# A change to a kernel

A Trainium2 kernel in raw Bass. Each change is traced through the code before it is run; then its result is given, and at the end why.

## The inputs

From the reference program:

~~~python
D_MODEL = 1024
BATCH = 1
SEQ = 512
DEPTH = 1
N_MIXERS = 2
N_ATTN_LAYERS = (DEPTH + N_MIXERS - 1) // N_MIXERS
N_FOURIER_LAYERS = DEPTH // N_MIXERS
N_DIFF_HEADS = 8
DIFF_HEAD_DIM = D_MODEL // N_DIFF_HEADS // 2
DIFF_V_DIM = 2 * DIFF_HEAD_DIM
Q_BLOCK = 128
N_FOURIER_GROUPS = 4
FOURIER_GROUP_DIM = D_MODEL // N_FOURIER_GROUPS
N_EXPERT_GROUPS = 4
EXPERTS_PER_GROUP = 4
N_EXPERTS = N_EXPERT_GROUPS * EXPERTS_PER_GROUP
EXPERT_TOP_K = 2
D_EXPERT = D_MODEL // 2
N_ADA = 6
ADA_INIT_SCALE = 0.5
EPS = 1e-6
DEPTH_2 = 2
N_ATTN_HEADS = 8
HEAD_DIM = D_MODEL // 16
ATTN_DIM = N_ATTN_HEADS * HEAD_DIM
FORGET_BIAS_MEAN = 3.0
POOL_WINDOWS = (2, 4, 8, 16)
N_POOL_GROUPS = len(POOL_WINDOWS)
POOL_GROUP_DIM = D_MODEL // 8
POOL_DIM = N_POOL_GROUPS * POOL_GROUP_DIM
EVEN_IN_DIM = 3 * ATTN_DIM + N_ATTN_HEADS + POOL_DIM
EVEN_MIX_DIM = ATTN_DIM + POOL_DIM
CONV_DIM = D_MODEL
CONV_WIDTH = 31
D_FF = 2816
FFN_CONV_WIDTH = 3
N_EVEN = (DEPTH_2 + 1) // 2
def setup_inputs(seed=0):
    out = dict(first_inputs(seed))
    for name, value in second_inputs(seed + 1).items():
        if name != "x":
            out[name + "_2"] = value
    return out
def setup_inputs(seed=0):
    import zlib
    import numpy as np
    out = dict(_drawn_inputs(seed))
    spreads = {}
    factors = {'norm_mix': 5.969,
     'norm_ffn': 4.306,
     'attn_lam_q1': 200.0,
     'attn_lam_k1': 53.16,
     'attn_lam_q2': 8.0,
     'attn_lam_k2': 8.0,
     'attn_subln': 6.316,
     'router_group_b': 8.0,
     'router_expert_b': 8.0,
     'even_q_norm_g_2': 6.118,
     'even_k_norm_g_2': 4.964,
     'odd_dw_b_2': 3.254,
     'odd_ln_b_2': 6.627,
     'ffn_conv_b_2': 3.172}
    for name, (base, spread) in spreads.items():
        noise = np.random.default_rng([zlib.crc32(name.encode()), seed]).standard_normal(out[name].shape)
        drawn = base * np.exp(spread * noise) if base else spread * noise
        out[name] = __import__('jax').numpy.asarray(drawn.astype(out[name].dtype))
    for name, factor in factors.items():
        out[name] = (out[name] * factor).astype(out[name].dtype)
    return out
~~~

## The kernel

This version passes the check below. Parts that the changes do not touch are left out, as marked.

~~~python
from contextlib import ExitStack
import concourse.bass as bass
from concourse import mybir
F32 = mybir.dt.float32
F32R = mybir.dt.float32r
I32 = mybir.dt.int32
U32 = mybir.dt.uint32
ALU = mybir.AluOpType
ACT = mybir.ActivationFunctionType
AX = mybir.AxisListType
P = 128
T = 512
NT = T // P
D = 1024
KC = D // P
H = 8
DH = 64
NE = 16
NG = 4
FE = 512
FEC = FE // P
FF = 2816
FC = FF // P
WIN = (2, 4, 8, 16)
TAPS = 31
SLOTS = 4
AHEAD = 2
RING = 12
PARTS_M = 6
AHEAD_M = 4
# ... lines 31 to 36 stand in the diff
A_GROUPS = 32 // SLOTS
STREAM_B = 180
POOL_TAPS = 9
PE_TAPS = 6
DVE_TAPS = TAPS - POOL_TAPS - PE_TAPS
LAST_MORE = 10
LAM_INIT = 0.2
Q2, K2, U2, OUT2 = 4, 5, 6, 16
GSTEPS = NT * H
SPREAD_AFTER = {15: 4, 16: 5, 18: 6, 19: 7}
OUT_BANKS = (3, 5, 1, 7, 3, 5, 1, 7)
OUT_EARLY = {22: ((0, 4), (1, 4)), 23: ((0, 5), (1, 5)), 24: ((0, 0), (1, 0), (2, 4)), 25: ((0, 1), (1, 1), (2, 5)),
             26: ((2, 0), (2, 1), (0, 6), (1, 6)), 27: ((2, 6), (0, 2), (1, 2), (2, 2)),
             28: ((3, 4), (3, 5), (3, 0), (3, 1)), 29: ((0, 7), (1, 7), (2, 7), (3, 6)), 30: ((3, 2), (3, 7))}
class Cols:
    def __init__(self, widths):
        self.at, self.n = {}, 0
        for name, w in widths:
            self.at[name] = (self.n, w)
            self.n += w
    def __getitem__(self, name):
        a, w = self.at[name]
        return slice(a, a + w)
CONST = Cols([("eps", 1), ("eps2", 1), ("one", 1), ("pick", NT * P), ("ident", P), ("upto", P), ("before", P), ("dist", 2 * T - P), ("causal", P),
              ("iota", P), ("slope", H), ("pri", NG), ("tok", NT),
              ("invcount", NG * 16), ("pair", P)])
PARAM = Cols([("ada_b", 6 * KC), ("norm_mix", KC), ("norm_ffn", KC), ("norm_final", KC),
              ("subln", 1), ("lam", 4), ("router_b", NG + NE), ("even_norm", KC), ("b_f", H),
# ... lines 65 to 71 left out
        self.before = before
# ... lines 73 to 110 left out
        loaded, before = self.loaded[c % RING]
# ... lines 112 to 124 left out
def build(nc, a, out):
    ctx = ExitStack()
    with ctx:
# ... lines 128 to 141 left out
        tmp = sb("tmp", [P, 4, T])
# ... lines 143 to 148 left out
        at_p = tmp
# ... lines 150 to 172 left out
        with ExitStack() as st:
# ... lines 174 to 182 left out
            hd_bias = sb("hd_bias", [P, 2, 2 * T - P], stack=st)
        with ExitStack() as st:
# ... lines 185 to 189 left out
            win_tmp = sb("win_tmp", [P, 16 + T], stack=st)
# ... lines 191 to 207 left out
        with ExitStack() as st:
# ... lines 209 to 214 left out
            prod = sb("prod", [P, 4, T], stack=st)
# ... lines 216 to 219 left out
        with ExitStack() as st:
# ... lines 221 to 243 left out
            lg = sb("lg", [P, NT, NG + NE], stack=st)
            r44 = sb("r44", [P, 8, NT, 4], stack=st)
            r16 = sb("r16", [P, 3, NT, NE], stack=st)
            pos = sb("pos", [P, 2, NT], stack=st)
            gates = sb("gates", [P, 2, NT], stack=st)
            gate_parts = sb("gate_parts", [P, 2, 2 * NT], F32R, stack=st)
            numbers = sb("numbers", [P, 2, 2, NT], stack=st)
            slot_table = sb("slot_table", [P, NE, FIELDS], stack=st)
            slot_gate = sb("slot_gate", [P, NE], stack=st)
            slot_rows_f = sb("slot_rows_f", [P, 2, NE], stack=st)
            slot_rows = sb("slot_rows", [P, 2, NE], U32, stack=st)
            slot_src, slot_dst = slot_rows[:, 0], slot_rows[:, 1]
            shift_read, shift_rows = e_x[1], e_y[1]
            std_of = tmp[:, 0].rearrange("p (t c) -> p t c", t=NT)
            router_c = e_y0[:, 10 * (NG + NE):11 * (NG + NE)]
            r_tok = e_y0[:, 12 * (NG + NE):12 * (NG + NE) + NT]
            gain_diag = [(e_silu, e_hid)[k // 4][:, k % 4 * P:(k % 4 + 1) * P] for k in range(KC)]
            wr_part = e_y0[:, 0:KC * (NG + NE)].rearrange("p (k n) -> p k n", k=KC)
            wr_sum = e_y0[:, KC * (NG + NE):(KC + 1) * (NG + NE)]
        h_dram = nc.dram_tensor("h_dram", (T, D), F32, kind="Internal").ap()
        s_dram = nc.dram_tensor("s_dram", (1, D), F32, kind="Internal").ap()
        y_dram = nc.dram_tensor("y_dram", (2 * T, D), F32, kind="Internal").ap()
        c_dram = nc.dram_tensor("c_dram", (H, T), F32, kind="Internal").ap()
        ps = ctx.enter_context(nc.psum_tensor("ps", [P, 8, T], F32))
        SSQ, RB = 7, 6
        def o_bank(h):
            return SSQ if h < 5 or h == H - 1 else h - 5
        def s_bank(g):
# ... lines 272 to 277 stand in the diff
            return g // 8, g % 2, g % 8 // 2
        def turned_at(t):
            return (0, 2, 4, 0)[t]
        R_AT = 2 * P
        LAM_AT = T - 2
        STEPS = NT * H
        CARRY = STEPS - 6
        V_MM = 2 * NT - 1
        EARLY = CONST["pick"].stop
        LATE_STEPS = 20
        def C(name, i=0, w=None):
            s = CONST[name]
            return const[:, s] if w is None else const[:, s.start + i:s.start + i + w]
        def PR(name, i=0, w=None):
            s = PARAM[name]
            return param[:, s] if w is None else param[:, s.start + i:s.start + i + w]
        def PR_at(name, i, per=1, off=0):
            s = PARAM[name]
            at = i * per + (s.start + off)
            return param[:, at:at + 1] if isinstance(i, int) else param[:, bass.ds(at, 1)]
        sa = Stream(sem, "a", a["w_a"], raw, w_hi, w_lo)
        def sems(names):
            return [sem(n) for n in names.split()]
        in_const, in_x, in_x1, in_param, in_c = sems("in_const in_x in_x1 in_param in_c")
        in_ada = [sem(f"in_ada{f}") for f in range(KC)]
        in_late = [sem(f"in_late{s}") for s in range(SLOTS)]
        sb_ = Stream(sem, "b", a["w_b"], raw, w_hi, w_lo, in_late, 16 * KC)
        fetched = [sem(f"fetched{s}") for s in range(2)]
# ... lines 306 to 312 left out
        x_new, sq_done, sq_free = sems("x_new sq_done sq_free")
# ... lines 314 to 352 left out
        def _(sp):
# ... lines 354 to 434 left out
            for n, m in enumerate(LAST_FIRST):
                sp.wait_ge(x_new, 6 * KC + n + 1)
# ... lines 437 to 439 left out
        def _(act):
            norm = [0]
            def rms_square(n, j, k, ready=None, src=x, sem=x_new):
# ... lines 443 to 446 left out
                act.wait_ge(sq_free, KC * n + j + 1)
                act.activation(tmp[:, j % 4], src[:, k], ACT.Square).then_inc(sq_done, 1)
            def squares_of_both(ready):
                for j, k in enumerate(LAST_FIRST):
                    act.wait_ge(x_new, ready + j + 1)
                    act.wait_ge(sq_free, KC * 2 + max(4, 2 * j - 2))
                    act.activation(tmp[:, j % 4], x[:, k], ACT.Square).then_inc(sq_done, 1)
            def sqrt_table():
                act.activation(scrap[:, 0:1], ones[:, 0:1], ACT.Sqrt)
            def rms_squares(n, ready=None, src=x, order=range(KC), sem=x_new):
                for j, k in enumerate(order):
                    rms_square(n, j, k, ready, src, sem)
            def gained_hi(k, f, ready):
                act.wait_ge(x_new, ready + k + 1)
# ... lines 461 to 471 left out
            def rms_std(n):
                act.wait_ge(sq_free, 4 + KC * (n + 1))
                act.activation(std, ps[:, sum_bank(n), 0:P], ACT.Sqrt, bias=C("eps"), scale=1.0 / D).then_inc(std_done, 1)
            def hi_parts(at, bias=None, after={}):
                for k in range(KC):
                    act.wait_ge(t_done, at + k + 1)
                    if bias is None:
                        ins = act.activation(h_hi[:, k], tmp[:, k % 4], ACT.Copy)
                    else:
                        ins = act.activation(h_hi[:, k], tmp[:, k % 4], ACT.Identity, bias=bias(k))
# ... lines 482 to 490 left out
            for k in range(KC):
                if k == KC // 2:
                    act.wait_ge(in_x1, 16)
                act.wait_ge(sq_free, k + 1)
                act.activation(tmp[:, k % 4], x[:, k], ACT.Square).then_inc(sq_done, 1)
# ... lines 496 to 498 left out
            for k in range(KC):
                act.wait_ge(t_done, k + 1)
                act.activation(h_hi[:, k], tmp[:, k % 4], ACT.Identity, bias=mod[:, k:k + 1]).then_inc(hhi_done, 1)
                sa.split_hi(act, 0, k + 1)
            def stage_bias(h):
                if h >= 2:
                    act.wait_ge(s_free, NT * (h - 1))
                act.activation(hd_bias[:, h % 2], C("dist"), ACT.Copy, scale=C("slope", h, 1)).then_inc(hd_ready, 1)
# ... lines 507 to 520 left out
            def evict_qk(c, bank):
                h, key = (c - KC) // 2, c % 2
                sa.multiplied(act, 0, c)
                act.activation(hd_qk[:, h % 2, key], ps[:, bank], ACT.Copy, scale=1.0 if key else DH ** -0.5)\
# ... lines 525 to 557 left out
            evict_qk(KC + 2, SSQ)
# ... lines 559 to 561 left out
            for g in range(STEPS):
# ... lines 563 to 568 left out
                if g < CARRY and g % 2:
                    evict_qk(KC + 3 + g // 2, SSQ)
# ... lines 571 to 663 left out
            act.activation(rms_t[:, 1], ps[:, SSQ, 0:P], ACT.Sqrt, bias=C("eps"), scale=1.0 / D).then_inc(std_done, 1)
            act.sem_inc(sq_done, KC)
# ... lines 666 to 677 left out
            def square_qk(i, key):
                bank = 5 if key else 3 if i else SSQ
# ... lines 680 to 682 left out
                act.activation(sq2[:, key], ps[:, bank], ACT.Square).then_inc(b_sq, 1)
            def ln_qk(i, key):
                act.wait_ge(b_ms, 2 * i + key + 1)
                bank = SSQ if i else 2 + key
                act.activation(sq2[:, key], ps[:, bank], ACT.Ln, bias=C("eps")).then_inc(b_ln, 1)
# ... lines 688 to 693 left out
            def pooled_hi(g):
                act.wait_ge(pool_mm, g + 1)
                act.activation(a_hi[:, NG + g], ps[:, SSQ], ACT.Copy, scale=PR("pool_scale", g, 1)).then_inc(hhi_done, 1)
# ... lines 697 to 699 left out
            def g_exps(g):
                n = (head_step(g)[2] + 1) * P
                act.wait_ge(g_nm, g + 1)
                act.activation(tmp[:, g % 4, 0:n], tmp[:, g % 4, 0:n], ACT.Exp, bias=at_nm[:, g % 2, 0:1],
# ... lines 704 to 767 left out
            def ffn_act(f, n, t_at, i0, c0):
                rms_std(n)
                sb_.split_hi(act, i0, c0 + AHEAD)
                def up(it, first):
                    for c in range(SLOTS):
                        p, val = c // 2, c % 2
                        if c or not first:
# ... lines 775 to 777 left out
                        act.activation(tmp[:, c], ps[:, c], ACT.Identity,
                                       scale=PR_at("ffn_w", it, 6, 3 * p + (f * 2 + val) * 3 * FC + 2),
                                       bias=PR_at("ffn_b", it, 2, p + (f * 2 + val) * FC)).then_inc(tap0, 1)
                        if val:
                            act.wait_ge(conv_done, it * 4 + (f * 2 * FC + 4 + c))
                            act.activation(tmp[:, c - 1], tmp[:, c - 1], ACT.Silu).then_inc(silu2, 1)
                            act.wait_ge(gv_done, it * 2 + (f * FC + p + 1))
                            at = slice(p, p + 1) if first else bass.ds(it * 2 + p, 1)
                            act.activation(gv_hi[:, at], tmp[:, c:c + 1], ACT.Copy).then_inc(ghi_done, 1)
# ... lines 787 to 801 left out
            def conv_act(it, first):
                for c in range(SLOTS):
                    if c or not first:
                        sb_.split_hi(act, it + 22, 2 + c + AHEAD)
                    if c % 2:
# ... lines 807 to 813 left out
                                           scale=PR_at("dw_w", it, 2 * TAPS, p * TAPS + POOL_TAPS + j))\
                               .then_inc(diag_done, 1)
                        act.wait_ge(glu_done, it * 2 + (2 + p + 1))
                        act.activation(part[:, p], glu[:, p, 0:T], ACT.Copy,
                                       scale=PR_at("dw_w", it, 2 * TAPS, p * TAPS)).then_inc(prod_done, 1)
                        for j in range(1, POOL_TAPS):
                            n = p * (POOL_TAPS - 1) + j - 1
                            act.wait_ge(part_step, it * (2 * POOL_TAPS - 2) + (n + 1))
                            act.activation(prod[:, n % 4], glu[:, p, j:j + T], ACT.Copy,
                                           scale=PR_at("dw_w", it, 2 * TAPS, p * TAPS + j)).then_inc(prod_done, 1)
            for j in range(LAST_MORE):
                act.activation(diag_last[:, j], C("ident"), ACT.Copy,
                               scale=PR("dw_w", (KC - 1) * TAPS + POOL_TAPS + PE_TAPS + j, 1)).then_inc(diag_more, 1)
            conv_act(0, True)
            with act.Fori(1, KC // 2) as it:
                conv_act(it, False)
            rms_squares(7, ready=0, src=conv, sem=centred)
            rms_std(7)
            sb_.split_hi(act, 26, 2 + AHEAD)
            for k in range(KC):
                act.wait_ge(t_done, 5 * KC + k + 1)
                act.activation(act_out[:, k], tmp[:, k % 4], ACT.Silu, bias=PR("ln_b", k, 1)).then_inc(ln_silu, 1)
                act.wait_ge(ln_silu, k + 1)
                act.activation(c_hi[:, k], act_out[:, k], ACT.Copy).then_inc(hhi_done, 1)
            split_and_square(sb_, 26, 2, KC, 8, 5 * KC, 1, gain=1)
            ffn_act(1, 8, 6 * KC, 28, 2)
        @block.tensor
        def _(pe):
# ... lines 842 to 852 stand in the diff
                                     skip_group_check=True)
                last.then_inc(rb_done, 1)
            def unread(n):
                for _ in range(n):
                    pe.matmul(ps[:, 2], C("ident"), const[:, 0:T], start=True, stop=True, skip_group_check=True)
            def rms_sums(n, src=None, first=0):
                for k in range(first, KC):
                    if k == KC - 1 and n != MEAN:
                        unread(1)
                    rms_sum(n, k, src)
                if n != MEAN:
                    unread(2)
                pe.wait_ge(rstd_done, n + 1)
                spread(rstd, RB)
                unread(4)
            def parts_made(k, at):
                pe.wait_ge(hlo_done, at + k + 1)
            def product(dst, w, k, first, last, src_hi=None, src_lo=None):
                hi, lo = w
                a_hi = h_hi[:, k] if src_hi is None else src_hi
                a_lo = h_lo[:, k] if src_lo is None else src_lo
                pe.matmul(dst, hi, a_hi, start=first, stop=False, skip_group_check=True)
                pe.matmul(dst, hi, a_lo, start=False, stop=False, skip_group_check=True)
                return pe.matmul(dst, lo, a_hi, start=False, stop=last, skip_group_check=True)
            def two_products(i, c, banks, at=None, stream=sb_, between=None, src=None):
                stream.ready(pe, i, c + 1)
                for k in range(KC):
                    if between is not None:
                        between(k)
                    if at is not None and at(k) is not None:
                        parts_made(k, at(k))
# ... lines 884 to 888 left out
            def product_t(dst, w, k, t, first, last):
                hi, lo = w
                tok = slice(t * P, (t + 1) * P)
                pe.matmul(dst, h_hi[:, k, tok], hi, start=first, stop=False, skip_group_check=True)
# ... lines 893 to 895 left out
            pe.sem_inc(sq_free, 4)
            pe.wait_ge(ones_done, 1)
            for k in range(KC):
                rms_sum(0, k)
# ... lines 900 to 911 left out
            def qk_part(c, bank, half):
# ... lines 913 to 916 left out
                for k in range(KC // 2 * half, KC // 2 * (half + 1)):
                    last = product(ps[:, bank], sa.parts(c, k), k, k == 0, k == KC - 1)
# ... lines 919 to 948 left out
            def turn_o(h):
                if h == 0:
                    pe.wait_ge(acc_free, 2 * H)
                elif h < 5 or h == H - 1:
# ... lines 953 to 989 left out
            qk_part(KC + 2, SSQ, 0)
            scores(0)
            scores(1)
            qk_part(KC + 2, SSQ, 1)
            turn(0)
            for g in range(STEPS):
                if g <= CARRY:
                    scores(g + 2)
                elif g + 3 < STEPS:
                    scores(g + 3)
                if g < CARRY:
                    qk_part(KC + 3 + g // 2, SSQ, g % 2)
                if g + 1 < STEPS:
                    turn(g + 1)
                values(g)
                if CARRY <= g < STEPS - 1:
                    turn_o(g - CARRY)
                if g == CARRY:
                    scores(g + 3)
                if g >= CARRY + 2:
                    first_outputs(g - CARRY - 2)
            turn_o(H - 3)
            turn_o(H - 2)
            first_outputs(4)
            turn_o(H - 1)
            for k in range(5, KC):
                first_outputs(k)
            pe.wait_ge(o_copied, STEPS - 1)
            for m in range(2, KC):
                sa.ready(pe, 6, m)
                if m >= 4:
                    pe.wait_ge(x_new, m - 1)
                for k in range(KC):
                    last = product(ps[:, p_bank(m)], sa.parts(m, k), k, k == 0, k == KC - 1)
                    if m == 2 and k == 0:
                        pe.wait_ge(wr_step, 2)
                        pe.matmul(ps[:, 0, 0:NG + NE], ones[:], wr_sum, start=True, stop=True, skip_group_check=True)\
                            .then_inc(bias_mm, 1)
                    if m == 4 and k == 3:
                        pe.wait_ge(in_param, 48)
                        pe.wait_ge(wr_step, 4)
                        pe.wait_ge(gain_diag_done, KC)
# ... lines 1032 to 1047 stand in the diff
                turn_scaled(k, 2)
            pe.wait_ge(std_done, 2)
            pe.matmul(ps[:, SSQ, R_AT:R_AT + NT], std, C("pick").rearrange("p (t c) -> p t c", t=NT)[:, :, 0], start=True,
                      stop=True, skip_group_check=True).then_inc(rb_done, 1)
            for k in range(KC // 2, KC):
                turn_scaled(k, 2)
            pe.wait_ge(shift_done, 1)
            def add_shift(t):
                pe.wait_ge(std_split, t + 1)
                for b in range(2):
                    last = pe.matmul(ps[:, turned_at(t) + b], std_of[:, t], shift_rows[:, b * T:(b + 1) * T], start=False,
                                     stop=True, skip_group_check=True)
                last.then_inc(h_turned, 1)
            add_shift(0)
            add_shift(1)
            pe.wait_ge(h_tok_done, 1)
            for k in range(KC // 2):
                turn_scaled(k, 3)
            pe.wait_ge(route_sel, 3)
            pe.matmul(ps[:, RB, 0:NT * NE], C("before"), r16[:, 0], start=True, stop=False, skip_group_check=True)
            for d in range(1, NT + 1):
                last = pe.matmul(ps[:, RB, d * NE:(NT + 1) * NE], ones[:], r16[:, 0, 0:NT + 1 - d], start=False,
                                 stop=(d == NT), skip_group_check=True)
            last.then_inc(router_mm, 1)
            add_shift(2)
            for k in range(KC // 2, KC):
                turn_scaled(k, 3)
            add_shift(3)
            def slots_of(made):
                pe.wait_ge(onehot_done, made)
                for b in range(2 * NT):
                    last = pe.matmul(ps[:, SSQ, 0:NE * FIELDS], onehot[:, b // NT, b % NT],
# ... lines 1080 to 1101 left out
            def expert_in(base, c0, bank, second_half=None):
                for b in range(4):
# ... lines 1104 to 1106 left out
                    for j in range(2):
                        hi, lo = sm.parts(c0 + b, j, FE)
                        k = 2 * b + j
                        pe.matmul(ps[:, bank], e_hi[:, k], hi, start=(k == 0), stop=False, skip_group_check=True)
                        pe.matmul(ps[:, bank], e_lo[:, k], hi, start=False, stop=False, skip_group_check=True)
                        last = pe.matmul(ps[:, bank], e_hi[:, k], lo, start=False, stop=(k == KC - 1), skip_group_check=True)
# ... lines 1113 to 1175 left out
            pe.wait_ge(x_new, KC + 2)
            for j, k in enumerate(LAST_FIRST):
                pe.wait_ge(sq_done, 2 * KC + j + 1)
                sum_of(tmp[:, j % 4], 0, j == 0, j == KC - 1)
                sum_of(tmp[:, j % 4], P, False, j == KC - 1, gain_sq[:, k])
# ... lines 1181 to 1197 left out
            def in_part(c, bank, k0, k1):
                for k in range(k0, k1):
                    last = product(ps[:, bank], sb_.parts(c, k), k, k == 0, k == KC - 1)
                if k1 == KC:
                    last.then_inc(sb_.used, 1)
            def q_part(i, k0, k1):
                if k0 == 0:
# ... lines 1205 to 1207 left out
                    elif i:
                        pe.wait_ge(qk_new, 2 * i - 1)
                in_part(Q2 + 3 * i, 3 if i else SSQ, k0, k1)
            def k_part(i, k0, k1):
                if k0 == 0:
# ... lines 1213 to 1215 left out
                    else:
                        pe.wait_ge(x_new, 3 * KC)
# ... lines 1218 to 1226 left out
            def mean_square(i, key):
# ... lines 1228 to 1230 left out
                elif i >= 2:
                    pe.wait_ge(hlo_done, 3 * KC + i - 1)
                elif i == 1:
                    pe.wait_ge(qk_new, 1)
                bank = SSQ if i else 2 + key
                pe.matmul(ps[:, bank], C("pair"), sq2[:, key], start=True, stop=True, skip_group_check=True).then_inc(b_ms, 1)
# ... lines 1237 to 1242 left out
            def running_sum():
                pe.wait_ge(f_step, 4)
                first = True
                for t in range(NT):
                    for j in range(t + 1):
                        last = pe.matmul(ps[:, RB, (NT + t) * H:(NT + t + 1) * H], C("upto") if j == t else ones[:],
                                         fl[:, 4, j * H:(j + 1) * H], start=first, stop=(j == t), skip_group_check=True)
                        first = False
# ... lines 1251 to 1260 left out
            def pooled(g):
# ... lines 1262 to 1266 left out
                pe.matmul(ps[:, SSQ], w_pool[:, g], win[:, g, 16:], start=True, stop=True, skip_group_check=True)\
# ... lines 1268 to 1283 left out
            def g_turn(g):
# ... lines 1285 to 1287 left out
                for k in range(head_step(g)[2] + 1):
                    last = pe.transpose(ps[:, 4, k * P:(k + 1) * P], tmp[:, g % 4, k * P:(k + 1) * P], C("ident"))
# ... lines 1290 to 1301 left out
            def out_part(m, k, last_k=False):
                if m not in began:
                    sb_.ready(pe, 0, OUT2 + m)
                    if m >= 4:
                        pe.wait_ge(x_new, 3 * KC + m - 4 + 1)
                    elif m == 3:
                        pe.wait_ge(hlo_done, 3 * KC + NG)
                    elif m == 2:
# ... lines 1310 to 1335 left out
            g_turn(0)
            for g in range(GSTEPS):
                i, t = g // 8, g % 8
                more = i + 1 < H // 2
                if g % 2 == 0 and g + 2 < GSTEPS:
                    g_scores(g // 2 + 1)
                if g == 26:
                    pooled(3)
                if more:
                    if t < 2:
                        k_part(i + 1, 4 * t, 4 * t + 4)
                    elif t < 6:
                        u_part(i + 1, 2 * t - 4, 2 * t - 2)
                    elif i + 2 < H // 2:
                        q_part(i + 2, 4 * t - 24, 4 * t - 20)
                    if t in (1, 2):
                        mean_square(i + 1, t - 1)
                    if t == 7:
                        pooled(i)
                for m, k in OUT_EARLY[g] if g in OUT_EARLY else ():
                    out_part(m, k)
                if g % 2:
                    g_values(g // 2)
                if g + 1 < GSTEPS:
                    g_turn(g + 1)
            for m in range(4):
                out_part(m, 3, True)
# ... lines 1363 to 1370 stand in the diff
                    sb_.ready(pe, i, c0 + m)
                    pe.wait_ge(x_new, x_at + m - 1)
# ... lines 1373 to 1384 stand in the diff
                def up(it, c):
                    sb_.ready(pe, it + i0, c0 + c)
                    pe.wait_ge(conv_done, it * 4 + (f * 2 * FC + c + 1))
                    for k in range(KC):
                        last = product(ps[:, c], sb_.parts(c0 + c, k), k, k == 0, k == KC - 1)
                    last.then_inc(sb_.used, 1)
                pe.wait_ge(conv_done, f * 2 * FC + 2)
                pe.wait_ge(x_new, (3 if f == 0 else 5) * KC + KC - 1)
                two_products(i0, c0, 0, lambda k: h_at, between=statistics)
                for c in range(2, SLOTS):
                    up(0, c)
                with pe.Fori(1, 2 * FC // SLOTS) as it:
                    for c in range(SLOTS):
                        up(it, c)
                i1 = i0 + 2 * FC // SLOTS
                for half in range(2):
                    if half:
                        pe.wait_ge(conv_done, 4 + (f + 1) * 2 * FC)
                    for c in range(2):
                        if not half:
                            sb_.ready(pe, i1, c0 + c)
                            pe.wait_ge(glo_done, 2 + f * FC + c + 1)
                        for m in range(KC // 2 * (1 - half), KC // 2 * (2 - half)):
                            last = product(ps[:, m], sb_.parts(c0 + c, m), None, c == 0, False, gv_hi[:, c], gv_lo[:, c])
                        if half:
                            last.then_inc(sb_.used, 1)
                pe.wait_ge(glo_done, 2 + (f + 1) * FC)
                def down(i, c, k, first, last_k):
                    sb_.ready(pe, i, c)
                    for m in LAST_FIRST:
                        last = product(ps[:, m], sb_.parts(c, m), None, first, last_k, gv_hi[:, k], gv_lo[:, k])
# ... lines 1416 to 1426 left out
            pe.wait_ge(x_new, 4 * KC + 2)
            rms_sums(5)
            pe.wait_ge(x_new, 5 * KC)
            def taps(q, p):
                pe.wait_ge(glu_done, q + 3)
                pe.wait_ge(diag_done, (q + 1) * PE_TAPS)
                pe.wait_ge(sq_done, q + (MEAN * KC - 1))
# ... lines 1434 to 1436 left out
                for j in range(PE_TAPS + more):
                    by = diag[:, p, j] if j < PE_TAPS else diag_last[:, j - PE_TAPS]
                    last = pe.matmul(ps[:, 4 + p], by, glu[:, p, POOL_TAPS + j:POOL_TAPS + j + T],
                                     start=(j == 0), stop=(j == PE_TAPS + more - 1), skip_group_check=True)
                last.then_inc(pe_taps, 1)
            def chunk_pair(it, first):
                if first:
                    two_products(22, 2, 0, lambda k: 4 * KC + NG)
                for c in range(2 if first else 0, SLOTS):
# ... lines 1446 to 1450 left out
                    if c == 0 and not first:
# ... lines 1452 to 1459 left out
            for k in range(KC - 2):
                rms_sum(MEAN, k, conv)
            rms_sums(MEAN, src=conv, first=KC - 2)
# ... lines 1463 to 1466 left out
        def _(dve):
            def rms_spread(n, mean=False):
                if mean:
                    dve.wait_ge(sq_free, 4 + KC * (n + 1))
                    dve.tensor_scalar(rstd, ps[:, SSQ, 0:P], 1.0 / D, None, ALU.mult).then_inc(rstd_done, 1)
# ... lines 1472 to 1474 left out
            def normalise(h_at, gain, bias=None, after={}):
                def chunk(k):
                    dve.scalar_tensor_tensor(out=tmp[:, k % 4], in0=x[:, k], scalar=gain(k), in1=ps[:, RB],
                                             op0=ALU.mult, op1=ALU.mult).then_inc(t_done, 1)
                def lo(k):
                    dve.wait_ge(hhi_done, h_at + k + 1)
                    if bias is None:
                        ins = dve.tensor_tensor(h_lo[:, k], tmp[:, k % 4], h_hi[:, k].bitcast(F32), ALU.subtract)
                    else:
                        ins = dve.scalar_tensor_tensor(out=h_lo[:, k], in0=tmp[:, k % 4], scalar=bias(k),
# ... lines 1485 to 1509 left out
            for k in range(KC):
# ... lines 1511 to 1522 left out
                dve.scalar_tensor_tensor(out=tmp[:, k % 4], in0=x[:, k], scalar=scale1[:, k:k + 1], in1=rb_kept[:],
# ... lines 1524 to 1526 left out
                dve.scalar_tensor_tensor(out=h_lo[:, k], in0=tmp[:, k % 4], scalar=mod[:, k:k + 1],
# ... lines 1528 to 1539 left out
            def biased(g):
# ... lines 1541 to 1546 left out
                for half in range(2):
                    last = dve.tensor_tensor_reduce(
                        out=at_p[:, g % 2 * 2 + half], in0=ps[:, s_bank(g) + half],
                        in1=hd_bias[:, h % 2, (NT - 1 - q) * P:(NT - 1 - q) * P + T], scale=1.0, scalar=-BIG,
# ... lines 1551 to 1619 left out
            for m in range(KC):
# ... lines 1621 to 1637 left out
                dve.scalar_tensor_tensor(out=x[:, m], in0=ps[:, p_bank(m)], scalar=mod[:, 2 * KC + m:2 * KC + m + 1],
                                         in1=x[:, m], op0=ALU.mult, op1=ALU.add).then_inc(x_new, 1)
# ... lines 1640 to 1658 left out
            def fields(at):
                return tok_table[:, :, :, at:at + 2].rearrange("p b e f -> p f b e")
# ... lines 1661 to 1668 left out
            dve.reciprocal(r_tok, ps[:, SSQ, R_AT:R_AT + NT]).then_inc(rstd_done, 1)
# ... lines 1670 to 1757 left out
            with dve.Fori(0, n_rounds) as r:
# ... lines 1759 to 1761 left out
                dve.tensor_copy(slot_table[:].rearrange("p e f -> p (e f)"), ps[:, SSQ, 0:NE * FIELDS]).then_inc(slot_idx, 1)
# ... lines 1763 to 1799 left out
            for n, k in enumerate(LAST_FIRST):
                dve.wait_ge(y_turned, n + 1)
                dve.scalar_tensor_tensor(out=x[:, k], in0=ps[:, k], scalar=mod[:, 5 * KC + k:5 * KC + k + 1],
                                         in1=x[:, k], op0=ALU.mult, op1=ALU.add).then_inc(x_new, 1)
            sb_.split_lo(dve, 0, 0)
            dve.tensor_tensor(gain_e[:], PR("norm_final"), PR("even_norm"), ALU.mult)
            dve.wait_ge(sq_free, 4 + KC * 4)
            dve.tensor_scalar(rms_t[:, 3], ps[:, SSQ, 0:P], C("eps"), None, ALU.mult).then_inc(rms_step, 1)
            dve.wait_ge(rms_step, 1)
            dve.tensor_tensor(rms_t[:, 0], ps[:, SSQ, P:2 * P], rms_t[:, 3], ALU.add).then_inc(rms_step, 1)
# ... lines 1810 to 1820 left out
            for k in range(KC):
                dve.scalar_tensor_tensor(out=x[:, k], in0=x[:, k], scalar=PR("norm_final", k, 1), in1=ps[:, RB - 1],
                                         op0=ALU.mult, op1=ALU.mult).then_inc(x_new, 1)
# ... lines 1824 to 1847 left out
            def normed_qk(i, key):
                bank = 5 if key else 3 if i else SSQ
                gain = PR("k_norm") if key else gain_q[:, 0:1]
                dve.wait_ge(b_rt, 2 * i + key + 1)
                dve.scalar_tensor_tensor(out=qk2[:, i % 2, key], in0=ps[:, bank], scalar=gain, in1=sq2[:, key],
# ... lines 1853 to 1861 left out
            def pooled_lo(g):
                dve.wait_ge(hhi_done, 3 * KC + g + 1)
                dve.scalar_tensor_tensor(out=a_lo[:, NG + g], in0=ps[:, SSQ], scalar=PR("pool_scale", g, 1),
                                         in1=a_hi[:, NG + g].bitcast(F32), op0=ALU.mult, op1=ALU.subtract)\
                   .then_inc(hlo_done, 1)
            def g_biased(g):
# ... lines 1868 to 1871 left out
                elif q == 0:
# ... lines 1873 to 1877 left out
                dve.tensor_tensor_reduce(out=tmp[:, g % 4, 0:n], in0=ps[:, 2 * j, 0:n], in1=nck[:, h % 4, 0:n], scale=1.0,
# ... lines 1879 to 1884 left out
            def g_normed(g):
# ... lines 1886 to 1889 left out
                dve.tensor_scalar(tmp[:, g % 4, 0:n], tmp[:, g % 4, 0:n], at_r[:, g % 2, 0:1], None, ALU.mult)\
# ... lines 1891 to 1900 left out
            for g in range(GSTEPS):
# ... lines 1902 to 1918 left out
                for at, pool in ((2, 0), (10, 1), (18, 2), (24, 3)):
                    if g == at:
# ... lines 1921 to 1929 left out
            for m in range(KC):
                sb_.multiplied(dve, 0, OUT2 + m)
                dve.tensor_tensor(x[:, m], ps[:, OUT_BANKS[m]], x[:, m], ALU.add).then_inc(x_new, 1)
# ... lines 1933 to 1935 left out
            def add_projected(i, c0, done=0):
                for m in range(KC):
# ... lines 1938 to 1940 left out
                    dve.tensor_tensor(x[:, m], ps[:, 4 + m % 2], x[:, m], ALU.add).then_inc(x_new, 1)
                    gained_lo(m, 1, 6 * KC + NG)
            def ffn_dve(f, n, h_at, i0, c0):
# ... lines 1944 to 1949 left out
                def lo_part(it, p):
                    dve.wait_ge(ghi_done, it * 2 + (f * FC + p + 1))
                    at = slice(p, p + 1) if isinstance(it, int) else bass.ds(it * 2 + p, 1)
                    dve.tensor_tensor(gv_lo[:, at], tmp[:, 2 * p + 1:2 * p + 2], gv_hi[:, at].bitcast(F32), ALU.subtract)\
                       .then_inc(glo_done, 1)
                def up(it, first):
                    for c in range(SLOTS):
# ... lines 1957 to 1959 left out
                        if c or not first:
                            sb_.split_lo(dve, it + i0, c0 + c + AHEAD)
                        dve.wait_ge(tap0, it * 4 + (f * 2 * FC + c + 1))
                        for tap in (1, 0):
# ... lines 1964 to 1966 left out
                            dve.scalar_tensor_tensor(
                                out=tmp[:, c, back:], in0=ps[:, c, 0:T - back],
                                scalar=PR_at("ffn_w", it, 6, 3 * p + (f * 2 + val) * 3 * FC + tap),
                                in1=tmp[:, c, back:], op0=ALU.mult, op1=ALU.add).then_inc(tap1 if tap else conv_done, 1)
                        if val:
                            dve.wait_ge(silu2, it * 2 + (f * FC + p + 1))
                            dve.wait_ge(conv_done, it * 4 + (f * 2 * FC + 4 + c + 1))
                            dve.tensor_tensor(tmp[:, c], tmp[:, c - 1], tmp[:, c], ALU.mult).then_inc(gv_done, 1)
# ... lines 1975 to 1984 left out
                for n, m in enumerate(LAST_FIRST):
# ... lines 1986 to 1989 left out
                    dve.tensor_tensor(x[:, m], ps[:, m], x[:, m], ALU.add).then_inc(x_new, 1)
# ... lines 1991 to 2000 left out
            def at(ap, q):
                return ap[:, q:q + 1] if isinstance(q, int) else ap[:, bass.ds(q, 1)]
            def taps_dve(it, p):
                q = it * 2 + p
                own, fresh = ps[:, 4 + p:5 + p], ps[:, RB:RB + 1]
                for n in range(DVE_TAPS):
# ... lines 2007 to 2013 left out
                    else:
# ... lines 2015 to 2017 left out
                        dst = at(conv, q) if n == (DVE_TAPS - 1) // 2 * 2 else acc
# ... lines 2019 to 2024 left out
                dve.tensor_tensor(at(conv, q), at(conv, q), own, ALU.add).then_inc(sq_done, 1)
            def last_taps():
                q, p, own, fresh = KC - 1, 1, ps[:, 5], (ps[:, RB], ps[:, 0])
                count = DVE_TAPS - LAST_MORE
                for n in range(count):
# ... lines 2030 to 2035 left out
                    elif n:
# ... lines 2037 to 2047 left out
                dve.tensor_tensor(conv[:, q], conv[:, q], own, ALU.add).then_inc(sq_done, 1)
            def conv_pair(it, first):
                for c in range(SLOTS):
                    if c or not first:
                        sb_.split_lo(dve, it + 22, 2 + c + AHEAD)
                    if c % 2:
# ... lines 2054 to 2059 left out
                        if p:
                            taps_dve(it, 0)
                        elif not first:
                            taps_dve(it - 1, 1)
            conv_pair(0, True)
            with dve.Fori(1, KC // 2) as it:
                conv_pair(it, False)
            last_taps()
            rms_spread(MEAN, mean=True)
            dve.wait_ge(rb_done, MEAN + 1)
            for k in range(KC):
                dve.tensor_tensor(conv[:, k], conv[:, k], ps[:, RB], ALU.subtract).then_inc(centred, 1)
            rms_spread(7)
            sb_.split_lo(dve, 26, 2 + AHEAD)
            dve.wait_ge(rb_done, 8)
            for k in range(KC + 2):
                if k < KC:
                    if k >= 4:
                        dve.wait_ge(ln_silu, k - 3)
                    dve.scalar_tensor_tensor(out=tmp[:, k % 4], in0=conv[:, k], scalar=PR("ln_g", k, 1), in1=ps[:, RB],
                                             op0=ALU.mult, op1=ALU.mult).then_inc(t_done, 1)
                if k >= 2:
                    dve.wait_ge(hhi_done, 5 * KC + NG + k - 1)
                    dve.tensor_tensor(c_lo[:, k - 2], act_out[:, k - 2], c_hi[:, k - 2].bitcast(F32), ALU.subtract)\
                       .then_inc(hlo_done, 1)
            add_projected(26, 2, 1)
            ffn_dve(1, 8, 6 * KC + NG, 28, 2)
        @block.gpsimd
# ... lines 2088 to 2097 stand in the diff
            n_rounds = pool.value_load(rounds[0:1, 0:1], min_val=1, max_val=NT)
            pool.wait_ge(zeroed, 2)
            def column(ap, e):
                return ap[:, e:e + 1] if isinstance(e, int) else ap[:, bass.ds(e, 1)]
            def gather(r, e, s, copied):
                pool.wait_ge(e_turned, r * NE + e + 1)
                settle(0)
                pool.tensor_copy(src_e[:, s:s + 1], column(slot_src, e)).then_inc(idx_ready, 1)
                pool.wait_ge(idx_ready, copied)
                settle(1)
                if isinstance(e, int) and e == 1:
                    pool.wait_ge(h_stored, 16 * NT)
                pool.indirect_dma_start(e_x[s][:], None, h_dram, bass.IndirectOffsetOnAxis(ap=src_e[:, s:s + 1], axis=0),
                                        bounds_check=T - 1, oob_is_err=False).then_inc(fetched[s], 16)
            def scatter(r, e, s, copied):
                pool.tensor_copy(dst_e[:, s:s + 1], column(slot_dst, e)).then_inc(idx_ready, 1)
                pool.wait_ge(idx_ready, copied)
                pool.wait_ge(y_evicted, r * NE + e + 2)
                settle(3)
                pool.indirect_dma_start(y_dram, bass.IndirectOffsetOnAxis(ap=dst_e[:, s:s + 1], axis=0), e_y[s][:], None,
                                        bounds_check=2 * T - 1, oob_is_err=False).then_inc(scattered, 16)
            def scattered_to(r, e):
                pool.wait_ge(scattered, r * (16 * NE) + e * 16 + 16)
                settle(2).then_inc(y_free, 1)
            with pool.Fori(0, n_rounds) as r:
                pool.wait_ge(slot_idx, r * 3 + 3)
                done = r * (2 * NE - 1)
                for e in range(1, 4):
# ... lines 2126 to 2129 left out
                    gather(r, m * 2 + 5, 1, done + m * 4 + 7)
                    scattered_to(r, m * 2)
                    scatter(r, m * 2 + 1, 1, done + m * 4 + 8)
                    gather(r, m * 2 + 6, 0, done + m * 4 + 9)
                    scattered_to(r, m * 2 + 1)
                    scatter(r, m * 2 + 2, 0, done + m * 4 + 10)
                gather(r, NE - 1, 1, done + (2 * NE - 5))
                for e in range(NE - 5, NE):
                    scattered_to(r, e - 1)
                    scatter(r, e, e % 2, done + (2 * NE - 4 + e - (NE - 5)))
                scattered_to(r, NE - 1)
            pool.wait_ge(scattered, n_rounds * (16 * NE))
            pool.wait_ge(y_turned, KC)
            settle(0)
            pool.memset(u2[:, :, 0:16], 0.0).then_inc(zeroed, 1)
            pool.wait_ge(zeroed, 3)
            def window(g, d):
                n, w = g * (g + 1) // 2 + d, 2 ** d
                src = u2[:, g] if d == 0 else win[:, g] if (g - d) % 2 else win_tmp[:]
                dst = win_tmp[:] if (g - d) % 2 else win[:, g]
                if d == 0:
                    pool.wait_ge(zeroed, 3)
                    pool.wait_ge(u2_done, g + 1)
                else:
                    pool.wait_ge(win_step, n)
                pool.tensor_tensor(dst[:, 2 * w - 1:], src[:, 2 * w - 1:], src[:, w - 1:16 + T - w], ALU.add)\
                   .then_inc(win_step, 1)
# ... lines 2157 to 2162 stand in the diff
            pool.sem_inc(part_step, 4)
            with pool.Fori(0, KC // 2) as it:
                for p in range(2):
                    for j in range(1, POOL_TAPS):
                        n = p * (POOL_TAPS - 1) + j - 1
                        pool.wait_ge(prod_done, it * (2 * POOL_TAPS) + (p * POOL_TAPS + j + 1))
                        pool.wait_ge(part_step, it * (2 * POOL_TAPS - 2) + (n + 4))
# ... lines 2170 to 2175 stand in the diff
def constants():
    import numpy as np
    p = np.arange(P)[:, None]
    c = np.arange(P)[None, :]
    f = np.zeros((P, CONST.n), np.float32)
    f[:, CONST["ident"]] = p == c
    f[:, CONST["before"]] = p < c
    f[:, CONST["upto"]] = p <= c
    f[:, CONST["dist"]] = np.abs(p - (np.arange(2 * T - P)[None, :] - (T - P)))
    f[:, CONST["causal"]] = np.where(c <= p, 0.0, -BIG)
    f[:, CONST["iota"]] = c
    f[:, CONST["slope"]] = -2.0 ** (-8.0 * np.arange(1, H + 1) / H)
    f[:, CONST["pri"]] = NG - np.arange(NG)
    f[:, CONST["tok"]] = p + P * np.arange(NT)
    f[:, CONST["invcount"]] = np.concatenate([1.0 / np.minimum(np.arange(1, 17), w) for w in WIN])
    f[:, CONST["eps"]] = EPS
    f[:, CONST["eps2"]] = EPS * EPS
    f[:, CONST["pair"]] = (p // DH == c // DH) / DH
    f[:, CONST["one"]] = 1.0
    f[:, CONST["pick"]] = np.repeat(p == 32 * np.arange(NT)[None, :], P, 1)
    return f
def by_columns(w):
    k, m = w.shape[0] // P, w.shape[1] // P
    return w.reshape(k, P, m, P).transpose(2, 1, 0, 3).reshape(m, P, k * P)
def by_rows(w, n):
    r = 1024 // n
    return w.reshape(-1, r, P, n).transpose(0, 2, 1, 3).reshape(-1, P, 1024)
# ... lines 2203 to 2273 left out
~~~

## The check

Each version is built for the chip and then run in the instruction-level simulator with its race detector on. The run must end, and the outputs must be finite and agree with the reference within bounds. A version can fail by a data race, a semaphore race, a deadlock, NaN or inf, wrong values, a read of memory that it has not written, or a refusal by the build. The simulator fills memory that was never written with NaN and refuses most reads of bytes that still belong to an earlier tile.

## Change 1, to the kernel above

~~~diff
--- before.py
+++ after.py
@@ -31,6 +31,7 @@
 FIELDS = 5
 PHASE = 56
 MEAN = 6
+SUMMED = KC - 2
 EPS = 1e-6
 BIG = 1e30
 LAST_FIRST = [KC - 1, KC - 2] + list(range(KC - 2))
@@ -272,6 +273,8 @@
             return 0 if g >= CARRY else g % 2 * 2
         def p_bank(m):
             return 2 + m if m < 2 else 4 + m % 2
+        def squares_of(n):
+            return {1: hd_bias[:, 0, 0:T], 4: win_tmp[:, 0:T], 8: prod[:, 0]}[n]
         def sum_bank(n):
             return 2 if n == 4 else SSQ
         def head_step(g):
@@ -842,11 +845,19 @@
             def rms_sum(n, k, src=None):
                 pe.wait_ge(sq_done, KC * n + k + 1)
                 sum_of(tmp[:, k % 4] if src is None else src[:, k], 0, k == 0, k == KC - 1, bank=sum_bank(n))
-            def sum_of(sq, at, first, end, by=None, bank=SSQ):
+            def sum_of(sq, at, first, end, by=None, bank=SSQ, free=True):
                 for t in range(NT):
                     last = pe.matmul(ps[32 * t:32 * (t + 1), bank, at:at + P], ones[:, 0:32] if by is None else by, sq[:, t * P:(t + 1) * P],
                                      start=first, stop=end, skip_group_check=True, tile_position=(0, 32 * t))
-                last.then_inc(sq_free, 1)
+                if free:
+                    last.then_inc(sq_free, 1)
+            def rms_three(n, j):
+                if j == SUMMED - 1:
+                    pe.wait_ge(sq_free, 4 + KC * n + SUMMED)
+                    sum_of(squares_of(n), 0, True, False, bank=sum_bank(n), free=False)
+                elif j >= SUMMED:
+                    pe.wait_ge(sq_done, KC * n + j + 1)
+                    sum_of(tmp[:, j % 4], 0, False, j == KC - 1, bank=sum_bank(n))
             def spread(rows, bank):
                 for t in range(NT):
                     last = pe.matmul(ps[:, bank, t * P:(t + 1) * P], C("pick", t * P, P), rows, start=True, stop=True,
@@ -1032,16 +1043,12 @@
                         for j in range(3):
                             of_raw(j)
                     if m >= 4 and k == 4:
-                        rms_sum(1, m - 1)
+                        rms_three(1, m - 1)
                         of_raw(m - 1)
                 last.then_inc(sa.used, 1)
-                if m < 4:
-                    rms_sum(1, m - 2)
-                    if m == 3:
-                        rms_sum(1, 2)
             pe.wait_ge(x_new, KC)
             logits(KC - 1)
-            rms_sum(1, KC - 1)
+            rms_three(1, KC - 1)
             for t in range(2):
                 turn_scaled(KC - 1, t)
             for k in range(KC // 2):
@@ -1363,8 +1370,8 @@
             for m in range(4, KC):
                 for k in range(KC):
                     out_part(m, k, k == KC - 1)
-                for j in ((0, 1), (2,), (3, 4), (5,))[m - 4]:
-                    rms_sum(4, j)
+                if m == KC - 1:
+                    rms_three(4, SUMMED - 1)
             def project(i, c0, x_at, norm, h_at=0):
                 two_products(i, c0, 4, lambda k: h_at, src=(c_hi, c_lo))
                 for m in range(2, KC):
@@ -1373,12 +1380,12 @@
                     for k in range(KC):
                         last = product(ps[:, 4 + m % 2], sb_.parts(c0 + m, k), k, k == 0, k == KC - 1, c_hi[:, k], c_lo[:, k])
                     last.then_inc(sb_.used, 1)
-                    rms_sum(norm, m - 2)
+                    rms_three(norm, m - 2)
             def ffn_pe(f, n, h_at, i0, c0):
                 def statistics(k):
                     if k == 3:
-                        rms_sum(n, KC - 2)
-                        rms_sum(n, KC - 1)
+                        rms_three(n, KC - 2)
+                        rms_three(n, KC - 1)
                     if k == KC - 1:
                         pe.wait_ge(rstd_done, n + 1)
                         spread(rstd, RB)
@@ -2088,10 +2095,18 @@
         def _(pool):
             def settle(slot):
                 return pool.tensor_tensor(pool_carrier[:, slot:slot + 1], C("one"), C("one"), ALU.mult)
+            def add_squares(n):
+                total = squares_of(n)
+                for j in range(1, SUMMED):
+                    pool.wait_ge(sq_done, KC * n + j + 1)
+                    if j > 1:
+                        pool.wait_ge(sq_free, 4 + KC * n + j)
+                    pool.tensor_tensor(total, tmp[:, 0] if j == 1 else total, tmp[:, j % 4], ALU.add).then_inc(sq_free, 2 if j == 1 else 1)
             pool.sem_inc(idx_ready, 1)
             pool.sem_inc(y_free, 2)
             pool.wait_ge(x_new, 1)
             pool.memset(e_x[0][:], 0.0).then_inc(zeroed, 1)
+            add_squares(1)
             pool.wait_ge(shift_done, 1)
             pool.memset(e_x[1][:], 0.0).then_inc(zeroed, 1)
             pool.wait_ge(rounds_done, 1)
@@ -2157,6 +2172,7 @@
             for g in range(NG):
                 for d in range(g + 1):
                     window(g, d)
+            add_squares(4)
             pool.wait_ge(x_new, 5 * KC)
             settle(0)
             pool.sem_inc(part_done, 2)
@@ -2170,6 +2186,7 @@
                         pool.tensor_tensor(part[:, p], prod[:, n % 4], part[:, p], ALU.add).then_inc(part_step, 1)
                     pool.wait_ge(part_step, it * (2 * POOL_TAPS - 2) + (p * (POOL_TAPS - 1) + (POOL_TAPS - 1) + 4))
                     settle(p).then_inc(part_done, 1)
+            add_squares(8)
 def columns(v):
     import numpy as np
     return np.ascontiguousarray(np.reshape(v, (-1, P)).T)
~~~

### Trace

1. Hunks in order.
   - SUMMED = 6.
   - squares_of(n) names a scratch: hd_bias[:,0,0:512] for n=1, win_tmp[:,0:512] for n=4, prod[:,0] for n=8.
   - sum_of gains free. rms_three(n,j) does nothing for j<5, sums the scratch at j=5, and sums tmp[:,j%4] at j=6 and 7.
   - In the norm 1 loop, rms_sum(1,m-1) becomes rms_three(1,m-1), and the sums at m=2 and m=3 go.
   - In norm 4, only one call stays, at m=7.
   - project and statistics call rms_three.
   - Pool gains add_squares, called for n = 1, 4 and 8. It touches tmp, the scratch, sq_done and sq_free.

2. sq_free counts, n=1. The base is 4+8=12. Pool j=1 waits sq_done>=10, adds tmp[0]+tmp[1] and increments by 2, giving 14. j=2 waits 12+2=14, adds tmp[2] and gives 15. j=3 waits 15 and gives 16. j=4 waits 16 and reads tmp[0] again, giving 17. j=5 waits 17 and gives 18. PE at j=5 waits 4+8+6=18, sums the scratch with free=False, then j=6 and 7 give 20. `rms_std` waits 4+KC*2=20. The counts agree.

3. Can ACT overwrite a square too early? Square j=4 waits KC*n+5=13. Only Pool's first increment, to 14, passes it, and by then tmp[0] has been read. Square 5 waits 14, which is the same add, and it read tmp[1]. Square 6 waits 15, after j=2 read tmp[2]. Square 7 waits 16, after j=3 read tmp[3]. Closed by `.then_inc(sq_free, 2 if j == 1 else 1)`.

4. Is sq_free now a semaphore race, having two incrementing engines? PE's increments for j=6 and 7 follow its wait for Pool's total. Pool's first increment follows squares of the new norm. For norm 1 those come from x after attention, which consumed norm 0 entirely. For norms 4 and 8 the previous norm's std and spread lie upstream in the same way. Each wait has one set of increments that can meet it.

5. Pool read-after-write on total: the Trainium skill says on its GPSIMD page that consecutive Pool instructions are no barrier between cores. Here each add waits on the preceding add's completion through sq_free, and all partitions are a core's own. Operands are SBUF float tiles, with no PSUM. Legal.

6. Scratch for n=4: win_tmp. The last window, g=3 d=3, reads win_tmp and writes win. The new write waits sq_done>=34, squares of x after the output projections. Those need pooled(3), which reads win[:,3], so the earlier read is over. Width 512 fits in 528.

7. Scratch for n=8: prod[:,0]. Pool's last adds of prod are followed by its own `part_step` wait. ACT's last writes of prod precede those adds. The squares of norm 8 come after the whole convolution. Ordered.

8. Scratch for n=1: hd_bias belongs to an earlier inner stack, and the expert stack opens later and may place e_y0, e_silu or lg on the same bytes. wr_sum is already used at m=2, so some expert buffers live at this time. The allocations in lines 174-182 and 221-243 are left out, so the overlap stays undecided. Older reads of hd_bias by `biased` end with the attention, before x_new reaches 1.

9. PSUM. The group in bank 7 (norms 1 and 8) or bank 2 (norm 4) now starts at j=5 with start=True on four separate quadrants, and j=6 and 7 accumulate. The start only moves later within a span in which the old code already held the bank. Bank 2 is not in OUT_BANKS, and norms 1 and 8 project through banks 4 and 5. No conflict shows.

10. Deadlock. For n=1, Pool sits in add_squares(1) before the shift_done wait. The squares depend on x_new and on sq_free, which Pool itself feeds. PE's first wait on Pool is at m=6, for square 5, whose x[5] needs chunk 5, already multiplied. For n=8, PE at m=7 waits square 5, from chunk 5. For n=4 the call stands after m=7. No cycle shows in the printed lines.

11. Which waits left with the removed rms_sum calls? Each one held `pe.wait_ge(sq_done, KC * n + k + 1)`. Norm 4: out_part has its own x_new waits for m>=4. project: `pe.wait_ge(x_new, x_at + m - 1)` guards the bank. Sums at m=2 and m=3 of norm 1: chunk 4 into bank 4 waits x_new>=3, which covers chunk 2's evacuation, and m=5 waits x_new>=4, which covers bank 5.

12. One more in norm 1: at `m >= 4 and k == 4` the sum stood directly before `of_raw(m - 1)`. At m=4 the old line waited sq_done>=8+4=12. Square 3 is written by ACT only after x_new>=4, so x[:,3] was final before of_raw(3). Now rms_three(1,3) has j=3, which matches neither branch, so nothing is waited. What else covers x[:,3] at that point? The only printed wait on `x_new` is `pe.wait_ge(x_new, m - 1)`, that is x_new>=3, covering x[0] to x[2]. That suffices for the of_raw(0..2) calls at k=3, but x[3] is the fourth update.

13. Could that update be late? DVE writes x[:,3] from bank 5 after chunk 3's last matmul, with x_new going to 4. PE goes on into chunk 4 and reaches k=4 after waits that do not cover that update. Nothing orders the two. At m=5, rms_three(1,4) is also empty: x_new>=4 covers x[3], while of_raw(4) reads x[4], the fifth. At m=6, j=5 waits on Pool's total, which needs square 5 and so x[5]. At m=7, j=6 waits sq_done>=15. So exactly m=4 and m=5 are exposed.

14. Does of_raw wait by itself? Its body is left out. The tail gives a hint: `pe.wait_ge(x_new, KC)` stands before `logits(KC-1)`, so logits seems to carry no wait, and turn_scaled(KC-1,t) follows the sum in the way of_raw followed it. On the printed lines, of_raw relied on the sq_done wait.

15. Weighing. The counts, scratch lifetimes for norms 4 and 8, banks and legality hold. The open place is of_raw(3) and of_raw(4) reading x while DVE's `dve.scalar_tensor_tensor(out=x[:, m]...` has no ordering against them. The hd_bias overlap is a second, undecided risk of the same kind. The forecast is a data race between PE's read and DVE's write of x, unless the unseen of_raw waits for x_new.

Verdict before the run: it fails with a data race (chance of passing: 36 in 100).

### Result

The version failed with a data race.

~~~text
RaceCondition: Single-core race (core 0)
READ(x) without proper synchronization with prior op WRITE(x) which is DVE instruction #494, but this READ is only synchronized with DVE instructions through #493.
Prior Instruction I-8974 : DVE TensorScalarPtr wait:S[a_used]>=32 out=[dt.float32@x_set+1536:[[4096, 128], [1, 512]]] in=[dt.float32@ps_set+2560:[[4096, 128], [1, 512]], dt.float32@mod_set+19:[[48, 128], [1, 1]], dt.float32@x_set+1536:[[4096, 128], [1, 512]]] op0=AluOpType.mult reverse0=False op1=AluOpType.add reverse1=False apply_transpose=False is_tensor_scalar_addr=False is_scalar_tensor_tensor=True is_tensor_tensor_scan=False negate_second_output=False  update:S[x_new]++1
Current Instruction I-4261 :  PE Matmult out=[dt.float32@ps_set+3072:[[4096, 128], [1, 20]]] in=[dt.float32@w_r_set+60:[[160, 128], [1, 20]], dt.float32@x_set+1536:[[4096, 128], [1, 128]]] start_tensor_calc=False stop_tensor_calc=False tile_size=(128, 128) tile_position=(0, 0) 
~~~

## Trying a fix

Step 12 found this: the message's `x_set+1536` is x[:, 3], written by DVE #494 with `x_new` and read by PE I-4261, likely from `of_raw(3)`, synchronized only through #493. The repair needs `x_new >= m` before `of_raw(m - 1)`, covering `of_raw(4)` too.

~~~diff
--- before.py
+++ after.py
@@ -1045,4 +1045,5 @@
                     if m >= 4 and k == 4:
                         rms_three(1, m - 1)
+                        pe.wait_ge(x_new, m)
                         of_raw(m - 1)
                 last.then_inc(sa.used, 1)
~~~

DVE raises `x_new` once per updated chunk, so count m means x[:, m - 1] is written before `of_raw(m - 1)` reads it. That update needs chunk m - 1, already multiplied, and the old square wait implied the same count, so no deadlock should follow. No count or space changes. The remaining risk is a hidden second fault, chiefly `hd_bias` sharing bytes with an expert buffer whose left-out allocation cannot be placed; passing is still more likely. Chance of passing: 79 in 100.

The patched version passed the check.

The pass confirms that the missing `x_new` order was the fault and that `hd_bias` as scratch passes in the simulator; the patched version was not run on a chip. The wait is real order and cures the fault. At m = 6 and 7 it adds none that the waits in `rms_three` do not already imply. All of the change stays. That the read comes from `of_raw(3)` rests on a left-out body, as the try says.

## Why change 1 failed

The deciding rule is in the code and the message: a PE read needs a wait that covers the DVE write. The architecture page of the Trainium skill calls unsynchronised access by independent engines a real hazard, so a chip could compute router logits from a stale x. Before the change, the wait in `rms_sum(1, m - 1)` carried the order through ACT's square of the same chunk; the body of `rms_square` is partly left out.

The trace in hindsight. Steps 12 and 13 decided it, and they hold. The recounts of step 2 hold too: 12 to 14, then 15 to 18 on Pool, 20 after PE. One clause of step 9 is false: by `p_bank`, norm 1's chunks 0 and 1 go through banks 2 and 3, and only its later chunks through banks 4 and 5. None of these is bank 7, so the step's finding is not touched.

Step 14 guessed, from the tail, that `of_raw` waits for nothing itself, since its body is left out; the message settles that it has no sufficient wait. The case m = 5 was not run to a report of its own.

Step 8's doubt about `hd_bias` sharing bytes with expert buffers rested on left-out allocations. The patched version keeps the same scratch and passed, which clears it in the simulator only.

To carry over. When a call that both waits and sums is thinned so that some indices emit nothing, list for each such index the later reads and writes on that engine that the lost wait ordered, and check that a remaining wait covers each of them.
